# A change to a kernel

A Trainium2 kernel in raw Bass. Each change is traced through the code before it is run; then its result is given, and at the end why.

## The inputs

From the reference program:

~~~python
D_MODEL = 1024
BATCH = 1
SEQ = 256
DEPTH = 2
DEC_BATCH = 8
DEC_SEQ = 4
PAST_LEN = 256
PAGE_SIZE = 128
POOL_WIDTH = D_MODEL // 4
POOL_WINDOWS = (2, 4, 8, 16)
POOL_GROUPS = len(POOL_WINDOWS)
POOL_GROUP_WIDTH = POOL_WIDTH // POOL_GROUPS
POOL_BUF = max(POOL_WINDOWS) - 1
CONV_WIDTH = D_MODEL // 4
CONV_K = 31
CONV_BUF = CONV_K - 1
ATT_HEADS = 4
ATT_HEAD_DIM = D_MODEL // 8
ATT_WIDTH = ATT_HEADS * ATT_HEAD_DIM
ROT_DIM = ATT_HEAD_DIM // 4
ROPE_THETA = 500000.0
MOBA_BLOCK = 256
MOBA_TOPK = 3
MOBA_QUERY_ROWS = 128
MIX_WIDTH = POOL_WIDTH + CONV_WIDTH + ATT_WIDTH
IN_WIDTH = POOL_WIDTH + 2 * CONV_WIDTH + 3 * ATT_WIDTH
N_MEM = 256
MEM_HEADS = 4
MEM_HEAD_DIM = D_MODEL // MEM_HEADS
D_FF = ((8 * D_MODEL // 3 + 127) // 128) * 128
EPS = 1e-6
kernel_name = 'hybrid_pool_conv_moba_decoder_step'
~~~

The reference program's inputs, by name, type and shape:

~~~text
x_prompt: float32 [1, 256, 1024]
x_sample: float32 [8, 4, 1024]
cache_att_k: float32 [2, 20, 128, 4, 128]
cache_att_v: float32 [2, 20, 128, 4, 128]
cache_mem_k: float32 [2, 8, 256, 4, 256]
cache_mem_v: float32 [2, 8, 256, 4, 256]
state_pool: float32 [2, 8, 15, 256]
state_conv: float32 [2, 8, 30, 256]
page_table: int32 [8, 2]
mem_prompt: float32 [1, 256, 1024]
ln_ffn1: float32 [2, 1024]
w_ffn1_in: float32 [2, 1024, 5632]
w_ffn1_out: float32 [2, 2816, 1024]
ln_mix: float32 [2, 1024]
w_in: float32 [2, 1024, 2304]
pool_w: float32 [2, 4, 64, 64]
pool_scale: float32 [2, 256]
conv_dw_w: float32 [2, 31, 256]
conv_dw_b: float32 [2, 256]
conv_ln_g: float32 [2, 256]
conv_ln_b: float32 [2, 256]
conv_pw_w: float32 [2, 256, 256]
conv_pw_b: float32 [2, 256]
att_q_norm: float32 [2, 128]
att_k_norm: float32 [2, 128]
w_out: float32 [2, 1024, 1024]
ln_cross: float32 [2, 1024]
ln_mem: float32 [2, 1024]
w_cq: float32 [2, 1024, 1024]
w_ckv: float32 [2, 1024, 2048]
cq_norm: float32 [2, 256]
ck_norm: float32 [2, 256]
w_co: float32 [2, 1024, 1024]
ln_ffn2: float32 [2, 1024]
w_ffn2_in: float32 [2, 1024, 5632]
w_ffn2_out: float32 [2, 2816, 1024]
~~~

## The kernel

This version passes the check below. Parts that the changes do not touch are left out, as marked.

~~~python
from contextlib import ExitStack
import numpy as np
import concourse.bass as bass
from concourse import mybir
F32 = mybir.dt.float32
F32R = mybir.dt.float32r
I32 = mybir.dt.int32
ACT = mybir.ActivationFunctionType
ALU = mybir.AluOpType
AX = mybir.AxisListType
P = 128
D_MODEL, SEQ, DEPTH, SAMPLES, NEW, PAST, PAGE = 1024, 256, 2, 8, 4, 256, 128
TS = SAMPLES * NEW
T = SEQ + TS
KD = D_MODEL // P
D_FF = ((8 * D_MODEL // 3 + 127) // 128) * 128
KF = D_FF // P
POOL_W, CONV_W, HEADS, DH = 256, 256, 4, 128
ATT_W = HEADS * DH
WINDOWS = (2, 4, 8, 16)
PBUF, CONV_K = max(WINDOWS) - 1, 31
CBUF = CONV_K - 1
N_MEM, MDH = 256, 256
PAGES = PAST // PAGE
ROPE_DIM, THETA = DH // 4, 500000.0
# ... lines 26 to 30 left out
SHIFTS, LANES = 4, 32
TAP_GROUPS = (CONV_K + SHIFTS - 1) // SHIFTS
BLOCKS = CONV_W // LANES
XS = SEQ + SHIFTS * (TAP_GROUPS - 1)
COLS = {}
# ... lines 36 to 39 left out
N_CONST = _at
# ... lines 41 to 48 left out
EARLY_PARAMS = ("ln_ffn1", "ln_mix", "ln_cross", "ln_mem", "ln_ffn2")
# ... lines 50 to 61 stand in the diff
_u = _t = 0
for _name, _nu, _nt in (("f1in", KF, KF), ("f1out", 12, 4), ("win", 9, 0),
# ... lines 64 to 67 left out
        UNITS[_name] = _u
    TURNS.setdefault(_name, []).extend(range(_t, _t + _nt))
# ... lines 70 to 76 stand in the diff
FIRST = 0
WIN_USED = {2: 8, 4: 9}
WIN_TURN = {0: 0, 1: 1, 6: 2, 7: 3, 8: 4}
CKV_USED = 10
USED = 26
UNIT = 2048
OUT_PARTS = (8, 8, KF - 16)
def shape_constants():
# ... lines 85 to 96 left out
    inv, first = np.zeros((P, 2), np.float32), np.zeros((P, 2, max(WINDOWS)), np.float32)
    for g, win in enumerate(WINDOWS):
# ... lines 99 to 103 left out
    half = ROPE_DIM // 2
# ... lines 105 to 116 left out
def trunk_kernel(nc, a, o):
    with ExitStack() as ctx:
# ... lines 119 to 128 left out
        raw = sb("raw_weights", [2, UNIT])
        w_hi = sb("w_hi", [2, UNIT], F32R)
        w_lo = sb("w_lo", [2, UNIT], F32R)
        x = sb("x_residual", [KD, T])
        const = sb("shape_consts", [N_CONST])
# ... lines 134 to 145 left out
        pages = nc.alloc_sbuf_tensor_at("pages", [1, SAMPLES * PAGES], I32, offset=region(SAMPLES * PAGES))
# ... lines 147 to 159 left out
        y_hi = at("y_hi", [KD, T], F32R, y_at)
        y_lo = at("y_lo", [KD, T], F32R, y_at + 4 * KD * T)
# ... lines 162 to 169 left out
        norm_r = sb("norm_r", [T])
        kv_at = region(2 * 2048)
        mem_kv = at("mem_kv", [2, 2, D_MODEL], F32, kv_at)
        att_kv = at("att_kv", [2, PAGES, ATT_W], F32, kv_at)
        rows_in = at("rows_in", [2, 2, D_MODEL], F32, kv_at)
# ... lines 175 to 177 left out
        conv_acc = at("conv_acc", [2, T], F32, kv_at + 8192 + 16 * T)
# ... lines 179 to 193 left out
        g_hi = at("g_hi", [KF, T], F32R, arena)
        g_lo = at("g_lo", [KF, T], F32R, arena + 4 * KF * T)
# ... lines 196 to 203 left out
        v_t = az("v_t", [HEADS, T])
# ... lines 205 to 223 left out
        y_rows = at("y_rows", [3, D_MODEL], F32, y_at)
        assert cursor[0] <= nc.sbuf_usable_end, (cursor[0], nc.sbuf_usable_end)
        G = ctx.enter_context(nc.psum_tensor("pairs", [P, 2, 2, 512], F32))
        M = ctx.enter_context(nc.psum_tensor("fixed", [P, 4, 512], F32))
        SCORES, STAT, OUTS, NEWS, CX_OUTS = 0, 1, 2, 3, 1
        CONV_SUMS = (STAT, OUTS)
        def sem(name):
            return ctx.enter_context(nc.semaphore(name))
        raw_landed = [sem(f"raw_landed{i}") for i in range(2)]
        hi_ready, lo_ready, unit_used = sem("hi_ready"), sem("lo_ready"), sem("unit_used")
        acc_ready, acc_free = sem("acc_ready"), sem("acc_free")
        ident_landed, const_landed, rows_landed, pages_landed = (sem(n) for n in ("ident_landed", "const_landed", "rows_landed", "pages_landed"))
# ... lines 236 to 241 stand in the diff
        sq_ready, stat_ready, root_ready, h_ready = (sem(n) for n in ("sq_ready", "stat_ready", "root_ready", "h_ready"))
        gate_scaled, silu_ready, g_ready = sem("gate_scaled"), sem("silu_ready"), sem("g_ready")
        x_rounded, m_rounded = sem("x_rounded"), sem("m_rounded")
        gate_ready, zsq_ready, rq_ready, z_normed, z_done = (
            sem(n) for n in ("gate_ready", "zsq_ready", "rq_ready", "z_normed", "z_done"))
        mixer_idle, mixer_params, states_in = sem("mixer_idle"), sem("mixer_params"), sem("states_in")
# ... lines 248 to 263 left out
        conv_done, ln_sum, ln_centred, ln_sq, ln_var, ln_root, ln_out, conv_silu = (
            sem(n) for n in ("conv_done", "ln_sum", "ln_centred", "ln_sq", "ln_var", "ln_root", "ln_out", "conv_silu"))
        y_ready, m_ready, mk_sq, mk_root, mk_ready = (
            sem(n) for n in ("y_ready", "m_ready", "mk_sq", "mk_root", "mk_ready"))
        rows_ready, sample_rows_ready, final_landed = sem("rows_ready"), sem("sample_rows_ready"), sem("final_landed")
        final_turned = sem("final_turned")
# ... lines 270 to 278 left out
        def par(L, name, k=0):
            r = PROWS[name][0] + k
            return prm_all[:, L, r:r + 1]
# ... lines 282 to 301 left out
        def spread_q(dve, att):
            for d in range(1 if att else 2):
                src = (M[:, :, 0:TS].rearrange("p h (b t) -> p b h t", t=NEW) if att else
                       ap(z, d * T + SEQ, [[NEW, SAMPLES], [2 * T, HEADS], [1, NEW]]))
                last = dve.tensor_copy(diagonal(d), src)
# ... lines 307 to 313 left out
        def normalise_probs(dve, L, exp_sem, exp_value, tile, parts, done):
            dve.wait_ge(exp_sem, exp_value)
            dve.reciprocal(sm(48, 8), sm(24, 8))
            dve.drain()
# ... lines 318 to 338 stand in the diff
                    m, q = divmod(prev - UNITS[name], 3)
# ... lines 340 to 351 left out
        def by_quadrants(u):
            return 2 <= u % N_UNITS - UNITS["win"] <= 5
        def parts(u, half, n):
# ... lines 355 to 365 stand in the diff
                if UNITS[f] <= u < UNITS[f] + 12:
                    return OUT_PARTS[(u - UNITS[f]) % 3]
            return 8
# ... lines 369 to 376 stand in the diff
            return att_h[:, slot - 4] if slot >= 4 else (att_v2 if slot >= 2 else att_kv)[:, slot % 2]
# ... lines 378 to 432 left out
        def _(sp):
# ... lines 434 to 437 left out
            for half, (x_sem, w_sem) in enumerate(((x_first_landed, first_half_landed), (x_landed, raw_landed[0]))):
                s, k = slice(half * D_MODEL // 2, (half + 1) * D_MODEL // 2), slice(half * KD // 2, (half + 1) * KD // 2)
                sp.dma_start(rows_in[:, 0, :, s], x_rows[:, :, s]).then_inc(x_sem, 16)
                if half == 0:
                    sp.dma_start(x_sample_rows, a["x_sample"].rearrange("b t d -> (b t) d")).then_inc(x_sem, 16)
                for g in range(2):
                    sp.dma_start(first_raw[:, k, g, :], first_in[:, k, g, :]).then_inc(w_sem, 16)
# ... lines 445 to 469 stand in the diff
                    for n, nk in enumerate(OUT_PARTS):
                        load(L, 0, UNITS[name] + 3 * m + n, v[L, m, :, 8 * n:8 * n + nk, :], nk)
            def win(L):
                by_cols = a["w_in"].rearrange("l (k p) (m c) -> l m p k c", p=P, c=256)
                for n, (kind, m) in enumerate(WIN_UNITS):
                    if kind == "cols":
                        load(L, 0, UNITS["win"] + n, by_cols[L, m])
                    else:
                        c0 = 3 * 256 + (ATT_W if kind == "k" else 0)
                        rows = a["w_in"][L, 4 * m * P:4 * (m + 1) * P, c0:c0 + ATT_W].rearrange("(k p) c -> p k c", p=P)
                        load(L, 0, UNITS["win"] + n, rows, c=ATT_W)
# ... lines 481 to 483 left out
                    load(L, 0, UNITS[name] + n, v[L, m])
# ... lines 485 to 500 stand in the diff
                ffn_in(L, "f1in", a["w_ffn1_in"])
# ... lines 502 to 504 left out
                for n in range(2):
# ... lines 506 to 514 stand in the diff
                    rows, cols = slice(4 * (n % 2) * P, 4 * (n % 2 + 1) * P), slice(n // 2 * 512, (n // 2 + 1) * 512)
                    load(L, 0, UNITS["ckv"] + n, a["w_ckv"][L, rows, cols].rearrange("(k p) c -> p k c", p=P), c=512)
# ... lines 517 to 529 stand in the diff
            pool.memset(eps, EPS).then_inc(fills_done, 1)
            pool.memset(diag[:, :, :, :], 0.0).then_inc(fills_done, 1)
            pool.memset(pool_w[:, :, :], 0.0).then_inc(fills_done, 1)
            pool.wait_ge(pages_landed, 16)
            load_params(pool, LATE_PARAMS, rows_landed)
# ... lines 535 to 541 stand in the diff
                    return pool.tensor_tensor(out, a, b, ALU.add)
# ... lines 543 to 545 left out
                first = cc("inv_first").rearrange("p (c t) -> p c t", c=2)[:, c, :]
# ... lines 547 to 591 left out
                for name, tile in (("att_k", k_tok), ("att_v", v_tok)):
# ... lines 593 to 623 left out
        def _(act):
            def copy(out, in_):
# ... lines 626 to 632 stand in the diff
                else:
# ... lines 634 to 651 stand in the diff
                act.activation(norm_r[:, :], M[:, STAT, 0:T], ACT.Sqrt, bias=eps, scale=1.0 / D_MODEL).then_inc(root_ready, 1)
            def ffn(L, first, fin, fout):
# ... lines 654 to 665 left out
                after = (L, 1) if fout == "f1out" else (L + 1, 0)
# ... lines 667 to 674 left out
                if fout == "f1out":
                    split(L, 0, u0 + 12)
                elif L + 1 < DEPTH:
# ... lines 678 to 683 stand in the diff
            def memory_squares():
                act.wait_ge(mem_landed, 16)
# ... lines 686 to 688 left out
                act.activation(sm(3, 2), sm(1, 2), ACT.Sqrt, bias=eps, scale=1.0 / D_MODEL).then_inc(mem_sq, 1)
# ... lines 690 to 706 stand in the diff
                    copy(out, G[:, t % 2, 0, :]).then_inc(kt_half, 1)
                def att_keys(b):
# ... lines 709 to 711 left out
                    act.wait_ge(acc_ready, passed(L, 0, t))
# ... lines 713 to 841 left out
                for j in range(2):
# ... lines 843 to 846 left out
                    act.wait_ge(acc_ready, passed(L, 0, t))
                    copy(y_hi[:, 4 * j:4 * j + 4, 0:SEQ].rearrange("p (e k) t -> p e k t", e=2),
                         G[:, t % 2, :, :].rearrange("p e (k t) -> p e k t", k=2)).then_inc(cx_hi, 1)
                for n in range(4):
                    split(L, 0, UNITS["co"] + n + 1)
                    if n > 0:
                        norm_in(L, 3, n - 1)
                norm_in(L, 3, 3)
                ffn(L, 1, "f2in", "f2out")
            sample_rows(3)
        @block.vector
        def _(dve):
            def tt(out, in0, in1, op):
                return dve.tensor_tensor(out, in0, in1, op)
            def stt(out, in0, scalar, in1, op0, op1):
                return dve.scalar_tensor_tensor(out, in0, scalar, in1, op0, op1)
            def split(L, i, u, halves=range(2)):
                n = chunks_of(u) * 128
# ... lines 865 to 872 stand in the diff
                    if k < n and items[k][0] is not None:
                        items[k][0]()
                    if 1 <= k <= n:
                        _, src, hi, lo = items[k - 1]
                        dve.tensor_copy(hi, src)
                    if k >= 2:
                        _, src, hi, lo = items[k - 2]
# ... lines 880 to 883 left out
            def norm_in(L, n, m):
                rows_lo(L, n, m)
                if m > 0:
                    squares_sum(L, n, m)
            def rows_lo(L, n, m):
                for k in (2 * m, 2 * m + 1):
                    dve.wait_ge(x_rounded, L * 32 + 8 * n + k + 1)
                    stt(h_lo[:, k, :], x[:, k, :], par(L, NORMS[n], k), h_hi[:, k, :].bitcast(F32), ALU.mult, ALU.subtract).then_inc(h_ready, 1)
# ... lines 892 to 902 left out
            def scaled(out, in_):
                return tt(out, in_, ap(norm_r, 0, [[0, 2], [1, T]]), ALU.mult)
            def free(ins):
                return ins.then_inc(acc_free, 1)
            def acc(L, t, i=0):
                dve.wait_ge(acc_ready, passed(L, i, t))
                return G[:, t % 2, :, :]
            def residual(L, t, m, scale):
                pair = acc(L, t)
                free(stt(x[:, 2 * m:2 * m + 2, :], pair[:, :, 0:T], scale, x[:, 2 * m:2 * m + 2, :], ALU.mult, ALU.add))
            def ffn(L, which, fin, fout):
# ... lines 914 to 934 left out
                after = (L, 1) if fout == "f1out" else (L + 1, 0)
                for m in range(4):
                    for n in range(3 * m + 1, 3 * m + 4):
# ... lines 938 to 941 left out
                        if m > 0 and n == 3 * m + 1:
                            if after[0] < DEPTH:
                                norm_in(*after, m - 1)
                            else:
                                final_rows(m - 1)
                        if L == 0 and fout == "f1out" and n == 2:
# ... lines 948 to 958 stand in the diff
                dve.drain()
                for c in range(2):
                    dve.tensor_scalar(rows_in[:, 1, c, :], rows_in[:, 1, c, :], sm(3 + c), None, ALU.mult).then_inc(mem_norm, 1)
# ... lines 962 to 965 left out
            def final_rows(m):
                dve.wait_ge(final_turned, m + 1)
                dve.tensor_copy(y_rows[:, 0:2, 2 * m * P:2 * (m + 1) * P], M[:, 2 * (m % 2), :].rearrange("p (c d) -> p c d", c=2)
                                ).then_inc(rows_ready, 1)
            dve.sem_inc(acc_free, 2)
# ... lines 971 to 976 stand in the diff
                    ins = dve.tensor_copy(x[:, :, SEQ:T], bank[:, 0:KD * TS].rearrange("p (k t) -> p k t", k=KD))
                elif n == 5:
# ... lines 979 to 982 left out
                if n == 4:
# ... lines 984 to 991 stand in the diff
                    for m in range(2, 4):
                        rows_lo(L, 0, m)
# ... lines 994 to 996 left out
                dve.wait_ge(const_landed, 16)
# ... lines 998 to 1011 left out
                free(dve.drain())
                dve.memset(tap_cols[P - LANES:P, (TAP_GROUPS - 1) * BLOCKS:], 0.0)
                def unit_lo(n):
                    split(L, 0, UNITS["win"] + n + 1)
                    if n == 0:
                        norm_root(L, 1)
# ... lines 1018 to 1025 stand in the diff
                dve.drain()
# ... lines 1027 to 1032 left out
                for c in range(2):
                    last = dve.tensor_copy(conv_new(c)[:, :, CBUF:], fresh[:, 2 + c, :].rearrange("p (b t) -> p b t", b=SAMPLES))
# ... lines 1035 to 1078 left out
                tt(rope_tmp[:, :, :], M[:, 0:2, 0:T], sin2, ALU.mult)
                dve.drain()
# ... lines 1081 to 1093 stand in the diff
                    out = ap(probs, 2 * j * 384, [[384, 2], [256, 2], [1, P]])
                    tt(out, blocks, causal4, ALU.add)
# ... lines 1096 to 1104 left out
                for c in range(2):
                    last = stt(conv_acc[:, c, :], M[:, STAT, 0:T], -1.0 / CONV_W, conv_acc[:, c, :], ALU.mult, ALU.add)
                last.then_inc(ln_centred, 1)
                def value_tokens(c):
                    n = P if c < 2 else TS
                    dve.tensor_copy(v_tok[0:n, c, :], acc(L, TURNS["tok"][c])[0:n, 1, :]).then_inc(toks_taken, 1)
                def tokens_free(c):
                    dve.wait_ge(keys_taken, L * 3 + c + 1)
                    free(dve.drain())
# ... lines 1114 to 1116 left out
                tt(sprobs[:, PAST:], M[:, NEWS, 0:TS], cc("own"), ALU.add)
                dve.drain()
# ... lines 1119 to 1129 stand in the diff
                dve.wait_ge(s_turned, L * 2 + 1)
                spread_p(dve)
                dve.tensor_copy(new_probs_t[0:TS, :], M[0:TS, SCORES, PAST:PAST + ROWS]).then_inc(s_probs_t, 1)
                value_tokens(2)
# ... lines 1134 to 1149 stand in the diff
                free(dve.tensor_copy(pstate[0:CBUF, 1, :], pair[0:CBUF, 1, 256:512]))
# ... lines 1151 to 1269 left out
                def prompt_rows(j):
                    pair = acc(L, TURNS["cx_o"][j]).rearrange("p e (k t) -> p e k t", k=2)
                    hi = y_hi[:, 4 * j:4 * j + 4, 0:SEQ].rearrange("p (e k) t -> p e k t", e=2)
                    lo = y_lo[:, 4 * j:4 * j + 4, 0:SEQ].rearrange("p (e k) t -> p e k t", e=2)
                    dve.wait_ge(cx_hi, L * 2 + j + 1)
                    free(tt(lo, pair, hi.bitcast(F32), ALU.subtract))
                    return dve.drain()
# ... lines 1277 to 1294 left out
        def _(pe):
            def mm(out, lhsT, rhs, start=True, stop=True, **kw):
                return pe.matmul(out, lhsT, rhs, start=start, stop=stop, **kw)
# ... lines 1298 to 1300 left out
            def unit(L, i, u, pair, rhs, first=True, last=True, nk=8, k0=0, tokens=T, wait=None):
                for k in range(nk):
                    if k % (nk // 2) == 0:
                        pe.wait_ge(lo_ready, half_value(L, i, u, k // (nk // 2)) + 4)
                    if wait is not None:
                        wait(k0 + k)
                    r_hi, r_lo = rhs(k0 + k)
# ... lines 1308 to 1316 stand in the diff
                for k in range(2):
                    ins = mm(M[:, STAT, 0:T], ones[:, :], x_squares[:, k, :], k == 0, k == 1)
# ... lines 1319 to 1323 left out
            def ffn(L, which, n, fin, fout):
                def pair_in(i):
                    for j in range(2):
                        pair = take(L, TURNS[fin][j], i)
                        unit(L, i, UNITS[fin] + j, pair, h, wait=h_wait(L, n))
# ... lines 1329 to 1332 left out
                    pair_in(i)
# ... lines 1334 to 1339 stand in the diff
                        if q == 0 and m > 0 and fout == "f2out" and L + 1 == DEPTH:
# ... lines 1341 to 1348 stand in the diff
                pe.wait_ge(mem_norm, 2)
# ... lines 1350 to 1354 left out
            def final_turn(L, m):
                pe.wait_ge(acc_free, passed(L, 0, TURNS["f2out"][m]))
                if m > 1:
                    pe.wait_ge(rows_ready, m - 1)
                    pe.wait_ge(sample_rows_ready, m - 1)
                for c in range(3):
                    n = P if c < 2 else TS
                    for e in range(2):
                        at_e = (c % 2) * 2 * P + e * P
                        ins = turn(M[0:n, 2 * (m % 2) + c // 2, at_e:at_e + P], x[:, 2 * m + e, c * P:c * P + n])
                ins.then_inc(final_turned, 1)
# ... lines 1366 to 1389 left out
            for L in range(DEPTH):
# ... lines 1391 to 1404 left out
                def win(n):
                    pair = take(L, TURNS["win"][WIN_TURN[n]])
                    unit(L, 0, UNITS["win"] + n, pair, h, wait=h_wait(L, 1))
                    if n == 0:
                        norm(L, 1)
                def four_chunks(n, banks, first):
                    u = UNITS["win"] + n
                    for k in range(4):
                        if k % 2 == 0:
                            pe.wait_ge(lo_ready, half_value(L, 0, u, k // 2) + 4)
                        r_hi, r_lo = h(k + (0 if first else 4))
# ... lines 1416 to 1424 stand in the diff
                    for hd in range(HEADS):
                        ins = mm(M[head_rows(hd), SCORES, 0:PAST], diag[:, 0, b * HEADS + hd, :], att_kt[:, b % 2, hd, :],
                                 b == 0, b == SAMPLES - 1, skip_group_check=True)
# ... lines 1428 to 1438 stand in the diff
                    att_turned(b + 2)
                win(0)
# ... lines 1441 to 1461 left out
                pe.wait_ge(z_normed, L + 1)
# ... lines 1463 to 1470 stand in the diff
                        for hd in range(HEADS):
# ... lines 1472 to 1504 left out
                att_scores(SAMPLES - 2)
# ... lines 1506 to 1513 stand in the diff
                        hd = 2 * j + e
                        turn(pair[:, e, 0:P], probs[:, hd, 0:P])
# ... lines 1516 to 1521 stand in the diff
                ins.then_inc(ln_var, 1)
# ... lines 1523 to 1603 left out
                def ckv(n):
# ... lines 1605 to 1607 left out
                    for k in range(4):
                        if k % 2 == 0:
                            pe.wait_ge(lo_ready, half_value(L, 0, u, k // 2) + 4)
                        s = slice(k * 512, (k + 1) * 512)
                        row, first, last = 4 * (n % 2) + k, n % 2 == 0 and k == 0, n % 2 == 1 and k == 3
# ... lines 1613 to 1621 stand in the diff
                    for half in range(2):
                        pair = take(L, TURNS["mem_k"][2 * b + half])
                        for q in range(4):
                            for c in range(2):
                                hd = 4 * half + q
                                col = 256 * (q % 2) + P * c
# ... lines 1628 to 1755 left out
    ins = {key[3:]: nc.dram_tensor(key, a.shape, _mybir.dt.from_np(a.dtype), kind="ExternalInput").ap() for key, a in arrays.items()}
# ... lines 1757 to 1760 left out
~~~

## The check

Each version is built for the chip and then run in the instruction-level simulator with its race detector on. The run must end, and the outputs must be finite and agree with the reference within bounds. A version can fail by a data race, a semaphore race, a deadlock, NaN or inf, wrong values, a read of memory that it has not written, or a refusal by the build. The simulator fills memory that was never written with NaN and refuses most reads of bytes that still belong to an earlier tile.

## Change 1, to the kernel above

~~~diff
--- before.py
+++ after.py
@@ -50,12 +50,12 @@
 LATE_PARAMS = tuple(_n for _n in PROWS if _n not in EARLY_PARAMS)
 N_EARLY = sum(PROWS[_n][1] for _n in EARLY_PARAMS)
 N_LATE = N_PROWS - N_EARLY
-START_ORDER = (5, 0, 1, 4, 2, 3)
+START_ORDER = (5, 0, 4, 1, 2, 3)
 CX_ORDER = []
 for _n in range(4):
     CX_ORDER += ["mem_k"] * 4
 CX_ORDER += ["mkt", "mkt", "cx_s", "cx_s", "cx_pt", "cx_pt", "cx_o", "cx_o"]
-MIX_ORDER = (["state_in"] + ["win"] * 2 + ["q", "k"] + ["win", "win", "att_k", "win", "att_k"] + ["att_s"] * 2 + ["att_k"] * 6
+MIX_ORDER = (["state_in"] + ["win"] * 2 + ["q", "k"] + ["win", "win", "att_k", "att_k", "win"] + ["att_s"] * 2 + ["att_k"] * 6
              + ["att_pt"] * 2 + ["tok"] * 3 + ["pool", "state_out"] + ["att_o"] * 2 + ["pw"])
 WIN_UNITS = (("cols", 1), ("cols", 2), ("q", 0), ("q", 1), ("k", 0), ("k", 1), ("cols", 0), ("cols", 7), ("cols", 8))
 UNITS, TURNS = {}, {}
@@ -70,7 +70,6 @@
     _u += _nu
     _t += _nt
 N_UNITS = _u
-RING_UNITS = N_UNITS + N_UNITS % 2
 N_TURNS = _t
 assert N_TURNS % 2 == 0
 QUADS = ATT_W // 128
@@ -236,6 +235,7 @@
         mem_turned, mem_taken = sem("mem_turned"), sem("mem_taken")
         act_rows_landed = sem("act_rows_landed")
         mem_landed, x_landed = sem("mem_landed"), sem("x_landed")
+        last_summed, last_added = sem("last_summed"), sem("last_added")
         x_first_landed, first_half_landed = sem("x_first_landed"), sem("first_half_landed")
         fills_done, start_turned, start_taken = sem("fills_done"), sem("start_turned"), sem("start_taken")
         mem_sq, mem_norm = sem("mem_squared"), sem("mem_normed_s")
@@ -318,21 +318,23 @@
             for h in range(HEADS):
                 for c, s in enumerate(parts):
                     dve.tensor_scalar(tile[:, h, s], tile[:, h, s], sm(48 + 2 * h + c), None, ALU.mult).then_inc(done, 1)
+        def slot(L, u):
+            return (u + L * N_UNITS) % 2
         def raw_value(L, i, u):
-            per_layer = RING_UNITS // 2 - (u % 2) * (RING_UNITS - N_UNITS)
-            return 32 * (L * per_layer + i + u // 2 + 1)
+            past = sum((N_UNITS + 1 - slot(l, slot(L, u))) // 2 for l in range(L))
+            return 32 * (past + i + u // 2 + 1)
         def half_value(L, i, u, half):
-            return L * (2 * RING_UNITS) + i * 4 + (2 * u + half + 1)
-        def half_inc(u, half):
-            return 1 + (2 * (RING_UNITS - N_UNITS) if (u == N_UNITS - 1 and half) else 0)
+            return L * (2 * N_UNITS) + i * 4 + (2 * u + half + 1)
         def turn_value(L, i, t):
             return L * N_TURNS + i * 2 + (t + 1)
         def passed(L, i, t):
             return turn_value(L, i, t) + 2
         def release(u):
             prev = u - 2
-            if prev < 0:
+            if prev == -1:
                 return "turn", -1
+            if prev < -1:
+                return "unit", CKV_USED + 8 + 7 - USED
             for name in UNITS:
                 nu = {"f1out": 12, "f2out": 12}.get(name)
                 if nu and UNITS[name] <= prev < UNITS[name] + nu:
@@ -355,11 +357,11 @@
             if not by_quadrants(u):
                 return [slice(half * n, half * n + n)]
             return [slice(half * n + k * ATT_W, half * n + (k + 1) * ATT_W) for k in range(2)]
-        def loaded(tile, u, s):
-            cols = tile[:, u % 2, s]
+        def loaded(tile, L, u, s):
+            cols = tile[:, slot(L, u), s]
             return cols.rearrange("p (h j r) -> p h j r", h=HEADS, j=QUADS) if by_quadrants(u) else cols
-        def laid_out(tile, u, s):
-            cols = tile[:, u % 2, s]
+        def laid_out(tile, L, u, s):
+            cols = tile[:, slot(L, u), s]
             return cols.rearrange("p (j h r) -> p h j r", h=HEADS, j=QUADS) if by_quadrants(u) else cols
         def chunks_of(u):
             for f in ("f1out", "f2out"):
@@ -369,8 +371,14 @@
         def kv_slot(n):
             return n % 2 + (2 if n >= SAMPLES and n % 4 >= 2 else 0)
         def page_slot(n):
-            if n >= SAMPLES + 4:
+            if n in (6, 7):
+                return n
+            if SAMPLES <= n < SAMPLES + 2:
+                return 6 + n - SAMPLES
+            if SAMPLES + 4 <= n < SAMPLES + 6:
                 return n - SAMPLES
+            if SAMPLES + 6 <= n:
+                return n % 2
             return kv_slot(n)
         def page_tile(n):
             slot = page_slot(n)
@@ -445,25 +453,25 @@
             def load(L, i, u, src, nk=8, gates=False, c=256):
                 sp.wait_ge(lo_ready, half_value(L, i, u, 1))
                 sp.sem_inc(sp_passed, 1)
-                dst = raw[:, u % 2, 0:nk * 256]
+                dst = raw[:, slot(L, u), 0:nk * 256]
                 if gates:
                     dst = dst.rearrange("p (k g c) -> p k g c", g=2, c=P)
                     for g in range(2):
-                        sp.dma_start(dst[:, :, g, :], src[:, :, g, :]).then_inc(raw_landed[u % 2], 16)
+                        sp.dma_start(dst[:, :, g, :], src[:, :, g, :]).then_inc(raw_landed[slot(L, u)], 16)
                 else:
-                    sp.dma_start(dst.rearrange("p (k c) -> p k c", c=c), src).then_inc(raw_landed[u % 2], 32)
+                    sp.dma_start(dst.rearrange("p (k c) -> p k c", c=c), src).then_inc(raw_landed[slot(L, u)], 32)
             def ffn_in(L, name, w):
                 v = w.rearrange("l (k p) (g m c) -> l m p k g c", p=P, g=2, c=P)
                 for j in range(2):
                     if L > 0 or UNITS[name] + j > 0:
                         load(L, FIRST, UNITS[name] + j, v[L, j], gates=True)
-                if L == 0 and name == "f1in":
-                    sp.dma_start(const[:, P:], a["shape_constants"][:, P:]).then_inc(const_landed, 16)
-                    sp.dma_start(rows_in[:, 1, :, :], a["mem_prompt"].rearrange("o (c p) d -> p (o c) d", p=P)).then_inc(mem_landed, 16)
-                    sp.dma_start(pages[:, :], a["page_table"].rearrange("(o b) c -> o (b c)", o=1)).then_inc(pages_landed, 16)
                 with sp.Fori(1, KF // 2) as i:
                     for j in range(2):
                         load(L, i, UNITS[name] + j, v[L, i * 2 + j], gates=True)
+                if L == 0 and name == "f1in":
+                    sp.dma_start(rows_in[:, 1, :, :], a["mem_prompt"].rearrange("o (c p) d -> p (o c) d", p=P)).then_inc(mem_landed, 16)
+                    sp.dma_start(const[:, P:], a["shape_constants"][:, P:]).then_inc(const_landed, 16)
+                    sp.dma_start(pages[:, :], a["page_table"].rearrange("(o b) c -> o (b c)", o=1)).then_inc(pages_landed, 16)
             def ffn_out(L, name, w):
                 v = w.rearrange("l (k p) (m c) -> l m p k c", p=P, c=256)
                 for m in range(4):
@@ -485,16 +493,16 @@
             def cached_pages(L, order):
                 of = None
                 for n in order:
-                    b = n - SAMPLES
                     if n % SAMPLES != of:
                         of = n % SAMPLES
                         numbers = page_numbers(sp, of)
-                    if b < 2:
-                        sp.wait_ge(acc_ready, passed(L, 0, TURNS["att_k"][n - 2]))
-                    elif b < 4:
+                    if n in (6, 7, SAMPLES + 4, SAMPLES + 5):
+                        sp.wait_ge(acc_ready, passed(L, 0, TURNS["win"][WIN_TURN[8]]))
+                    elif n in (SAMPLES + 2, SAMPLES + 3):
                         sp.wait_ge(score_done, L * (2 * SAMPLES) + SAMPLES)
                     else:
-                        sp.wait_ge(acc_ready, passed(L, 0, TURNS["win"][WIN_TURN[8]]))
+                        last = {SAMPLES: 6, SAMPLES + 1: 7, SAMPLES + 6: 4, SAMPLES + 7: 5}.get(n, n - 2)
+                        sp.wait_ge(acc_ready, passed(L, 0, TURNS["att_k"][last]))
                     sp.sem_inc(sp_passed, 1)
                     load_pages(sp, L, n, numbers)
             for L in range(DEPTH):
@@ -506,9 +514,9 @@
                     load(L, 0, UNITS["wout"] + n, by_cols[L, n])
                 if L == 0:
                     sp.wait_ge(pages_landed, 16)
-                cached_pages(L, (2,))
+                cached_pages(L, (2, 3))
                 load(L, 0, UNITS["wout"] + 2, by_cols[L, 2])
-                cached_pages(L, (3, 4, 12, 5, 13, 6, 14, 7, 15, 8, 9, 10, 11))
+                cached_pages(L, (6, 7, 4, 12, 5, 13, 14, 15, 8, 9, 10, 11))
                 load(L, 0, UNITS["wout"] + 3, by_cols[L, 3])
                 square(L, "cq", a["w_cq"], range(4))
                 for n in range(8):
@@ -517,13 +525,18 @@
                 square(L, "co", a["w_co"], range(4))
                 ffn_in(L, "f2in", a["w_ffn2_in"])
                 ffn_out(L, "f2out", a["w_ffn2_out"])
-            for m in range(4):
+            def prompt_rows(s):
+                sp.dma_start(o["y_prompt"].rearrange("o (c p) d -> p (o c) d", p=P)[:, :, s], y_rows[:, 0:2, s]).then_inc(final_landed, 16)
+            for m in range(3):
                 s = slice(2 * m * P, 2 * (m + 1) * P)
                 sp.wait_ge(rows_ready, m + 1)
-                sp.dma_start(o["y_prompt"].rearrange("o (c p) d -> p (o c) d", p=P)[:, :, s], y_rows[:, 0:2, s]).then_inc(final_landed, 16)
+                prompt_rows(s)
                 sp.wait_ge(sample_rows_ready, m + 1)
                 sp.dma_start(o["y_sample"].rearrange("b t d -> (b t) d")[:, s], y_rows[0:TS, 2, s]).then_inc(final_landed, 16)
-            sp.wait_ge(final_landed, 128)
+            for e in range(2):
+                sp.wait_ge(rows_ready, 4 + e)
+                prompt_rows(slice((6 + e) * P, (7 + e) * P))
+            sp.wait_ge(final_landed, 144)
         @block.gpsimd
         def _(pool):
             pool.memset(ones[:, :], 1.0).then_inc(fills_done, 1)
@@ -535,7 +548,7 @@
             pool.dma_start(o["s_pool"][:, :, 0:PBUF - NEW, :], a["state_pool"][:, :, NEW:PBUF, :]).then_inc(carry_landed, 16)
             pool.dma_start(o["s_conv"][:, :, 0:CBUF - NEW, :], a["state_conv"][:, :, NEW:CBUF, :]).then_inc(carry_landed, 16)
             pool.wait_ge(fills_done, 4)
-            pool.wait_ge(start_taken, 6)
+            pool.wait_ge(start_taken, 4)
             pool.wait_ge(const_landed, 16)
             def pooling(c):
                 def add(out, a, b):
@@ -626,7 +639,7 @@
                 return act.activation(out, in_, ACT.Copy)
             def split(L, i, u, base=0):
                 n = chunks_of(u) * 128
-                act.wait_ge(raw_landed[u % 2], raw_value(L, i, u))
+                act.wait_ge(raw_landed[slot(L, u)], raw_value(L, i, u))
                 kind, n_before = release(u)
                 if kind == "turn":
                     act.wait_ge(acc_ready, passed(L, i, n_before))
@@ -634,18 +647,20 @@
                     act.wait_ge(unit_used, L * USED + n_before + 1)
                 for half in range(2):
                     for s in parts(u, half, n):
-                        last = copy(laid_out(w_hi, u, s), loaded(raw, u, s))
-                    last.then_inc(hi_ready, half_inc(u, half))
+                        last = copy(laid_out(w_hi, L, u, s), loaded(raw, L, u, s))
+                    last.then_inc(hi_ready, 1)
             NORMS = ("ln_ffn1", "ln_mix", "ln_cross", "ln_ffn2")
             def norm_in(L, n, m):
-                if n == 0 and L == 0:
-                    act.wait_ge(start_taken, (4, 4, 5, 6)[m])
-                elif n == 0:
+                if n == 0:
                     act.wait_ge(acc_free, passed(L - 1, 0, TURNS["f2out"][m]))
                 else:
                     act.wait_ge(acc_free, passed(L, 0, TURNS[("", "f1out", "wout", "co")[n]][m]))
+                rows_hi(L, n, m)
+                rows_squared(m)
+            def rows_hi(L, n, m):
                 for k in (2 * m, 2 * m + 1):
                     act.activation(h_hi[:, k, :], x[:, k, :], ACT.Copy, scale=par(L, NORMS[n], k)).then_inc(x_rounded, 1)
+            def rows_squared(m):
                 act.activation(x_squares[:, 2 * m:2 * m + 2, :], x[:, 2 * m:2 * m + 2, :], ACT.Square).then_inc(sq_ready, 1)
             def norm_root(L, n):
                 act.wait_ge(stat_ready, L * 4 + n + 1)
@@ -678,6 +693,12 @@
                     split(L + 1, 0, 0)
                 if after[0] < DEPTH:
                     norm_in(*after, 3)
+                else:
+                    s = slice(6 * P, 8 * P)
+                    act.wait_ge(final_turned, 5)
+                    copy(y_rows[0:TS, 2, s], M[0:TS, 3, 0:2 * P]).then_inc(sample_rows_ready, 1)
+                    act.wait_ge(sample_rows_ready, 4)
+                    act.dma_start(o["y_sample"].rearrange("b t d -> (b t) d")[:, s], y_rows[0:TS, 2, s]).then_inc(final_landed, 16)
             def sample_rows(m):
                 act.wait_ge(final_turned, m + 1)
                 copy(y_rows[0:TS, 2, 2 * m * P:2 * (m + 1) * P], M[0:TS, 2 * (m % 2) + 1, 0:2 * P]).then_inc(sample_rows_ready, 1)
@@ -690,17 +711,29 @@
             load_params(act, EARLY_PARAMS, act_rows_landed)
             act.wait_ge(fills_done, 4)
             copy(sm(95), eps)
+            def first_weights(half, landed, value):
+                act.wait_ge(landed, value)
+                s = slice(half * UNIT // 2, (half + 1) * UNIT // 2)
+                copy(w_hi[:, 0, s], raw[:, 0, s]).then_inc(hi_ready, 1)
+            def first_rows(n):
+                at_n = START_ORDER.index(n)
+                act.wait_ge(start_turned, at_n + 1)
+                copy(x[:, 2 * n:2 * n + 2, 0:SEQ], M[:, at_n % 4, :].rearrange("p (k t) -> p k t", k=2))
+                act.drain()
             for L in range(DEPTH):
                 if L == 0:
+                    first_weights(0, first_half_landed, 32)
+                    act.wait_ge(start_taken, 3)
+                    rows_hi(L, 0, 0)
+                    first_rows(1)
+                    rows_hi(L, 0, 1)
+                    first_weights(1, raw_landed[0], raw_value(L, 0, 0))
+                    first_rows(2)
+                    rows_hi(L, 0, 2)
+                    act.wait_ge(start_taken, 4)
+                    rows_hi(L, 0, 3)
                     for m in range(4):
-                        if m % 2 == 0:
-                            if m == 0:
-                                act.wait_ge(first_half_landed, 32)
-                            else:
-                                act.wait_ge(raw_landed[0], raw_value(L, 0, 0))
-                            s = slice(m * UNIT // 4, (m + 2) * UNIT // 4)
-                            copy(w_hi[:, 0, s], raw[:, 0, s]).then_inc(hi_ready, half_inc(0, m // 2))
-                        norm_in(L, 0, m)
+                        rows_squared(m)
                 ffn(L, 0, "f1in", "f1out")
                 def key_half(L, t, n, out):
                     act.wait_ge(acc_ready, passed(L, 0, t))
@@ -865,8 +898,8 @@
                 for half in halves:
                     dve.wait_ge(hi_ready, half_value(L, i, u, half))
                     for s in parts(u, half, n):
-                        last = tt(laid_out(w_lo, u, s), loaded(raw, u, s), laid_out(w_hi, u, s).bitcast(F32), ALU.subtract)
-                    last.then_inc(lo_ready, half_inc(u, half))
+                        last = tt(laid_out(w_lo, L, u, s), loaded(raw, L, u, s), laid_out(w_hi, L, u, s).bitcast(F32), ALU.subtract)
+                    last.then_inc(lo_ready, 1)
             def hi_lo(items, done, first_step=None):
                 n = len(items)
                 for k in range(n + 2):
@@ -948,11 +981,25 @@
                             memory_scaled()
                         if L == 0 and fout == "f1out" and n == 5:
                             memory_taken()
-                    residual(L, TURNS[fout][m], m, 0.5)
+                    if m < 3 or after[0] < DEPTH:
+                        residual(L, TURNS[fout][m], m, 0.5)
                 if after[0] < DEPTH:
                     norm_in(*after, 3)
                 else:
-                    final_rows(3)
+                    last_rows(L)
+            def last_rows(L):
+                pair = G[:, TURNS["f2out"][3] % 2, :, :]
+                for e in range(2):
+                    if e == 0:
+                        dve.wait_ge(last_summed, 1)
+                    else:
+                        dve.wait_ge(acc_ready, passed(L, 0, TURNS["f2out"][3]))
+                    stt(x[:, 6 + e, :], pair[:, e, 0:T], 0.5, x[:, 6 + e, :], ALU.mult, ALU.add).then_inc(last_added, 1)
+                for e in range(2):
+                    dve.wait_ge(final_turned, 4 + e)
+                    s = slice((6 + e) * P, (7 + e) * P)
+                    at_e = M[:, 2, :].rearrange("p (c e d) -> p c e d", c=2, e=2)[:, :, e, :]
+                    dve.tensor_copy(y_rows[:, 0:2, s], at_e).then_inc(rows_ready, 1)
             def memory_scaled():
                 dve.wait_ge(mem_sq, 1)
                 dve.reciprocal(sm(3, 2), sm(3, 2))
@@ -971,6 +1018,8 @@
             dve.sem_inc(lo_ready, 4)
             dve.sem_inc(mixer_idle, 1)
             for at_n, n in enumerate(START_ORDER):
+                if n in (1, 2):
+                    continue
                 dve.wait_ge(start_turned, at_n + 1)
                 bank = M[:, at_n % 4, :]
                 if n == 4:
@@ -984,8 +1033,8 @@
                     dve.drain()
                     split(0, 0, 0, (0,))
                     rows_lo(0, 0, 0)
-                    rows_lo(0, 0, 1)
             dve.drain()
+            rows_lo(0, 0, 1)
             for L in range(DEPTH):
                 if L == 0:
                     split(L, 0, 0, (1,))
@@ -1018,8 +1067,6 @@
                     dve.drain()
                 def win(n):
                     unit_lo(n)
-                    if n == 8:
-                        dve.wait_ge(acc_free, passed(L, 0, TURNS["att_k"][0]))
                     return acc(L, TURNS["win"][WIN_TURN[n]])
                 free(scaled(conv_a[:, :, :], win(0)[:, :, 0:T]))
                 free(scaled(conv_gate[:, :, :], win(1)[:, :, 0:T]))
@@ -1081,13 +1128,14 @@
                 tt(turned, turned, cos2, ALU.mult)
                 dve.drain()
                 tt(turned, turned, rope_tmp[:, :, :], ALU.add).then_inc(z_done, 1)
-                free(scaled(v_t[:, 2:4, :], win(8)[:, :, 0:T]))
+                split(L, 0, UNITS["wout"], (0,))
+                dve.wait_ge(acc_free, passed(L, 0, TURNS["att_k"][1]))
+                free(scaled(v_t[:, 2:4, :], acc(L, TURNS["win"][WIN_TURN[8]])[:, :, 0:T]))
+                split(L, 0, UNITS["wout"], (1,))
                 dve.wait_ge(sample_turned, L + 1)
                 spread_q(dve, att=True)
                 dve.tensor_copy(sample_qk[:, :, :, :], M[:, :, 0:2 * TS].rearrange("p h (g t) -> p h g t", g=2)).then_inc(q_diag_ready, 1)
                 for j in range(2):
-                    if j == 0:
-                        dve.wait_ge(acc_free, passed(L, 0, TURNS["att_k"][1]))
                     pair = acc(L, TURNS["att_s"][j])
                     blocks = pair.rearrange("p e (n c) -> p e n c", n=2)[:, :, :, 0:P]
                     causal4 = ap(const, COLS["causal"][0], [[0, 2], [0, 2], [1, P]])
@@ -1119,11 +1167,11 @@
                 dve.tensor_reduce(sm(64), sprobs[:, :], AX.X, ALU.max, negate=True)
                 dve.drain()
                 dve.tensor_scalar(sm(5), sm(64), DH ** -0.5, None, ALU.mult).then_inc(s_bias, 1)
-                value_tokens(0)
                 dve.wait_ge(s_exp, L * 2 + 1)
                 dve.reciprocal(sm(7), sm(6))
                 dve.drain()
                 dve.tensor_scalar(sprobs[:, :], sprobs[:, :], sm(7), None, ALU.mult).then_inc(s_probs, 1)
+                value_tokens(0)
                 tokens_free(0)
                 value_tokens(1)
                 tokens_free(1)
@@ -1134,16 +1182,15 @@
                 tokens_free(2)
                 dve.wait_ge(ln_root, L + 1)
                 dve.reciprocal(norm_r[:, :], norm_r[:, :])
-                dve.drain()
-                for c in range(2):
-                    last = stt(conv_acc[:, c, :], conv_acc[:, c, :], par(L, "conv_ln_g", c), norm_r[:, :], ALU.mult, ALU.mult)
-                last.then_inc(ln_out, 1)
                 pair = acc(L, TURNS["pool"][0])
                 dve.wait_ge(y_rounded, L * 4 + 2)
                 for c in range(2):
                     last = stt(y_lo[:, c, :], pair[:, c, 0:T], par(L, "pool_scale", c), y_hi[:, c, :].bitcast(F32), ALU.mult, ALU.subtract
                                ).then_inc(y_ready, 1)
                 free(dve.drain())
+                for c in range(2):
+                    last = stt(conv_acc[:, c, :], conv_acc[:, c, :], par(L, "conv_ln_g", c), norm_r[:, :], ALU.mult, ALU.mult)
+                last.then_inc(ln_out, 1)
                 pair = acc(L, TURNS["state_out"][0])
                 dve.tensor_copy(sstate[0:TS, :], pair[0:TS, 0, :])
                 dve.tensor_copy(pstate[0:PBUF, 0, :], pair[0:PBUF, 1, 0:256])
@@ -1308,9 +1355,9 @@
                     for m in range(2):
                         s = slice((2 * k + m) * P, (2 * k + m + 1) * P)
                         out = pair[:, m, 0:tokens]
-                        mm(out, w_hi[:, u % 2, s], r_hi, first and k == 0, False)
-                        mm(out, w_hi[:, u % 2, s], r_lo, False, False)
-                        ins = mm(out, w_lo[:, u % 2, s], r_hi, False, last and k == nk - 1)
+                        mm(out, w_hi[:, slot(L, u), s], r_hi, first and k == 0, False)
+                        mm(out, w_hi[:, slot(L, u), s], r_lo, False, False)
+                        ins = mm(out, w_lo[:, slot(L, u), s], r_hi, False, last and k == nk - 1)
                 return ins.then_inc(acc_ready if last else unit_used, 1)
             def norm(L, n):
                 pe.wait_ge(sq_summed, L * 4 + n + 1)
@@ -1334,6 +1381,9 @@
                 for m in range(4):
                     pair = take(L, TURNS[fout][m])
                     for q, nk in enumerate(OUT_PARTS):
+                        if q == 2 and m == 3 and fout == "f2out" and L + 1 == DEPTH:
+                            last_unit(L, pair, nk, 8 * q)
+                            continue
                         unit(L, 0, UNITS[fout] + 3 * m + q, pair, lambda k: (g_hi[:, k, :], g_lo[:, k, :]),
                                    q == 0, q == 2, nk, 8 * q,
                                    wait=(lambda k: pe.wait_ge(g_ready, L * (2 * KF) + which * KF + k + 1)) if m == 0 else None)
@@ -1341,8 +1391,30 @@
                             final_turn(L, m - 1)
                         if q == 0 and m == 1 and fout == "f1out" and L == 0:
                             memory_turn()
-                if fout == "f2out" and L + 1 == DEPTH:
-                    final_turn(L, 3)
+            def last_unit(L, pair, nk, k0):
+                u = UNITS["f2out"] + 11
+                for m in range(2):
+                    for k in range(nk):
+                        if m == 0 and k % (nk // 2) == 0:
+                            pe.wait_ge(lo_ready, half_value(L, 0, u, k // (nk // 2)) + 4)
+                        s = slice((2 * k + m) * P, (2 * k + m + 1) * P)
+                        out = pair[:, m, 0:T]
+                        mm(out, w_hi[:, slot(L, u), s], g_hi[:, k0 + k, :], False, False)
+                        mm(out, w_hi[:, slot(L, u), s], g_lo[:, k0 + k, :], False, False)
+                        ins = mm(out, w_lo[:, slot(L, u), s], g_hi[:, k0 + k, :], False, k == nk - 1)
+                    if m == 0:
+                        ins.then_inc(last_summed, 1)
+                ins.then_inc(acc_ready, 1)
+                for e in range(2):
+                    pe.wait_ge(last_added, e + 1)
+                    if e == 0:
+                        pe.wait_ge(rows_ready, 2)
+                        pe.wait_ge(sample_rows_ready, 2)
+                    for c in range(3):
+                        n = P if c < 2 else TS
+                        at_e = (c % 2) * 2 * P + e * P
+                        ins = turn(M[0:n, 2 + c // 2, at_e:at_e + P], x[:, 6 + e, c * P:c * P + n])
+                    ins.then_inc(final_turned, 1)
             def turn(out, in_, n=P):
                 return pe.transpose(out, in_, ident[0:n, 0:n])
             def memory_turn():
@@ -1416,9 +1488,9 @@
                         for j in range(QUADS):
                             out = banks[j]
                             s = slice((QUADS * k + j) * P, (QUADS * k + j + 1) * P)
-                            mm(out, w_hi[:, u % 2, s], r_hi, first and k == 0, False)
-                            mm(out, w_hi[:, u % 2, s], r_lo, False, False)
-                            ins = mm(out, w_lo[:, u % 2, s], r_hi, False, not first and k == 3)
+                            mm(out, w_hi[:, slot(L, u), s], r_hi, first and k == 0, False)
+                            mm(out, w_hi[:, slot(L, u), s], r_lo, False, False)
+                            ins = mm(out, w_lo[:, slot(L, u), s], r_hi, False, not first and k == 3)
                     ins.then_inc(unit_used if first else acc_ready, 1)
                 def att_scores(b):
                     pe.wait_ge(kt_whole, L * SAMPLES + b + 1)
@@ -1428,11 +1500,12 @@
                     ins.then_inc(score_done, 1)
                 def att_turned(b):
                     pair = take(L, TURNS["att_k"][b])
+                    tile = page_tile(b)
                     pe.wait_ge(kv_sem(False, b), kv_value(L, False, b))
                     for hd in range(HEADS):
                         for c in range(PAGES):
                             col = 256 * (hd % 2) + P * c
-                            ins = turn(pair[:, hd // 2, col:col + P], att_kv[:, b % 2, c, hd * P:(hd + 1) * P])
+                            ins = turn(pair[:, hd // 2, col:col + P], tile[:, c, hd * P:(hd + 1) * P])
                     ins.then_inc(acc_ready, 1)
                 def att_keys(b):
                     att_scores(b)
@@ -1463,8 +1536,8 @@
                 for g in range(2):
                     ins = mm(M[:, g, 0:T], cc("swap"), z[:, QUADS * g, :])
                 ins.then_inc(rope_turned, 1)
+                att_turned(1)
                 win(8)
-                att_turned(1)
                 pe.wait_ge(z_done, L * 2 + 1)
                 for g in range(2):
                     for j in range(QUADS):
@@ -1506,8 +1579,7 @@
                 for hd in range(HEADS):
                     ins = mm(M[head_rows(hd), NEWS, 0:TS], sample_qk[:, hd, 0, :], sample_qk[:, hd, 1, :])
                 ins.then_inc(news_done, 1)
-                att_scores(SAMPLES - 1)
-                for j in range(2):
+                def probs_turned(j):
                     pair = take(L, TURNS["att_pt"][j])
                     pe.wait_ge(p_probs, L * 16 + 4 * j + 4)
                     for e in range(2):
@@ -1516,6 +1588,9 @@
                         turn(pair[:, e, P:2 * P], probs[:, hd, P:2 * P])
                         ins = turn(pair[:, e, 2 * P:3 * P], probs[:, hd, 2 * P:3 * P])
                     ins.then_inc(acc_ready, 1)
+                probs_turned(0)
+                att_scores(SAMPLES - 1)
+                probs_turned(1)
                 pe.wait_ge(ln_sq, L + 1)
                 for c in range(2):
                     ins = mm(M[:, STAT, 0:T], ones[:, :], conv_sq[:, c, :], c == 0, c == 1)
@@ -1613,9 +1688,9 @@
                         for c in range(2):
                             tok = slice(c * P, (c + 1) * P)
                             out = M[:, 2 + c, :]
-                            mm(out, y_hi[:, row, tok], w_hi[:, u % 2, s], first, False)
-                            mm(out, y_hi[:, row, tok], w_lo[:, u % 2, s], False, False)
-                            ins = mm(out, y_lo[:, row, tok], w_hi[:, u % 2, s], False, last)
+                            mm(out, y_hi[:, row, tok], w_hi[:, slot(L, u), s], first, False)
+                            mm(out, y_hi[:, row, tok], w_lo[:, slot(L, u), s], False, False)
+                            ins = mm(out, y_lo[:, row, tok], w_hi[:, slot(L, u), s], False, last)
                     ins.then_inc(unit_used, 1)
                 def mem_keys(b):
                     pe.wait_ge(kv_sem(True, b), kv_value(L, True, b))
~~~

### Trace

1. Inventory, in diff order.
   - `START_ORDER` swaps 1 and 4. `MIX_ORDER` puts the second `att_k` turn before the last `win` turn. `RING_UNITS` goes.
   - New semaphores `last_summed`, `last_added`. `slot(L, u)` replaces `u % 2` for raw, w_hi and w_lo; `raw_value`, `half_value` and `release` are rewritten and `half_inc` removed.
   - `page_slot` gets new slots for 6..9, 14, 15; `cached_pages` gets new waits and order.
   - The const, memory and page-table loads move behind the sp loop. The final stores are split; the `final_landed` target becomes 144.
   - pool waits `start_taken` 4. ACT copies rows from the start banks in `first_rows(1)` and `first_rows(2)`, squares later, and stores the last sample rows.
   - DVE: `last_rows`, the start loop, the win 8 order, `value_tokens(0)` and `ln_out` positions.
   - PE: `last_unit`, `att_turned` through `page_tile`, `att_turned(1)` before `win(8)`, `probs_turned`.

2. Ring. KF = 22, and the units add up to 22+12+9+4+4+8+4+22+12 = 97 if every group has its visible size. Layer 1, unit 0 gets slot 1; `past` for slot 1 is (98-1)//2 = 48, the odd units of layer 0. Slot 0 gives 49. The load waits for `lo_ready` 194+2 = 196; layer 0 unit 95 leaves 4+192 = 196, and it is the previous user of slot 1. This agrees.

3. `release`. Layer 1 unit 1 follows unit 96, the end of turn -1: right. Unit 0 follows unit 95, partial unit index 10+8+7 = 25, so the wait is 26-1+1 = 26. For i > 0 and u = 0 this wait would be too weak. Does that occur? ACT splits unit 0 ahead (`split(L + 1, 0, 0)`), and `co` ends by splitting unit 0 of `f2in`, so the loop appears to split u+1 and u+2. The loop lines are left out; no fault is shown.

4. Start. at_n: 5→bank 0, 0→1, 4→2, 1→3, 2→0, 3→1. DVE takes 5, 0, 4, 3, four increments. ACT waits for 3 before `rows_hi(0,0,0)`: n=0, samples and parameters are in. `first_rows(1)` waits for `start_turned` 4 and reads bank 3; `first_rows(2)` waits for 5 and reads bank 0. DVE `split(0,0,0,(0,))` needs `hi_ready` 1, which ACT gives first; `rows_lo(0,0,1)` comes after the loop and needs `x_rounded` 4, which ACT gives without needing DVE's n=3. No cycle. `x_rounded` still counts k in order.

5. Mixer turns. DVE waits for `acc_free` of `att_k[1]` before it frees win 8, which is the turn just before win 8 in the new order, and PE issues `att_turned(1)` before `win(8)` to match. `att_turned(1)` does not depend on win 8. The ACT lines that free `att_k` are left out; nothing printed makes a cycle.

6. Pages. Slots 6, 7 hold keys 6, 7, then values 8, 9 after `att_k[6]`, `att_k[7]`. Values 14, 15 go to slots 0, 1 after `att_k[4]`, `att_k[5]`. Keys 2..5 wait for n-2. Slots 4..7 wait for win 8's turn, the last reader of h. 10 and 11 still wait for eight scores. Reads use `page_tile`. `kv_sem` and `kv_value` are left out; within each slot the load order stays ascending in n.

7. PE `last_unit`: nk = 6, halves at k = 0 and 3, both waited for in m = 0. The group stays open from q = 0, 1. DVE reads `pair[:, 0]` while PE writes `pair[:, 1]`; each is a 2 KiB bank, so they are apart. `last_summed` 1 then `acc_ready` cover the two reads.

8. The turns behind it. For e = 0 PE writes `M[:, 2, ...]` and bank 3, then increments `final_turned` to 4. For e = 1 it waits only for `last_added` 2 and writes bank 2 at `at_e` = 128 and 384. DVE adds both halves first, so `last_added` is 2 before or about when `final_turned` reaches 4. It then waits for 4+0 and copies the e = 0 columns out of bank 2. Is this copy ordered with PE's e = 1 transposes? `rows_ready` is waited for only at e = 0, value 2. Nothing orders them: one bank, all quadrants, a TensorE write beside a VectorE read. The Trainium skill on PSUM says such a pair raises `PSUM_COLLISION` even for disjoint columns. The old `final_turn` incremented once, after all six transposes, so it had no such overlap.

9. The last sample rows. ACT's new branch waits for `final_turned` 5, copies `M[0:TS, 3, 0:2 * P]` to `y_rows[0:TS, 2, 768:1024]`, waits for `sample_rows_ready` 4 and issues the DMA that reads these bytes. Is that the last ACT write to them? After the layer loop the kernel has `sample_rows(3)`, and no hunk touches it: the hunk at old 690 ends with offset 33 and the next, old 865 to new 898, has the same offset. `sample_rows(3)` waits for `final_turned` 4, already met, and writes `y_rows[0:TS, 2, 768:1024]` again. No wait on `final_landed` separates it from ACT's DMA. The engine writes bytes that an in-flight DMA reads. The values are equal, but the accesses are unordered.

10. Counts at the end: three prompt and three sample stores, two more prompt stores and ACT's one make 9, 9*16 = 144, so sp's wait ends. `rows_ready` reaches 5 and the waits are for 4 and 5. No hang here.

11. Remaining DVE moves: `ln_out` now follows `free(dve.drain())`, which also covers the reciprocal of `norm_r`. `value_tokens(0)` later only delays its turn. PE's `probs_turned(0)` before `att_scores(7)` needs `p_probs` only; no printed cycle.

12. Weighing. Ring, start and page changes close as far as printed. Two unordered pairs stand at the tail of layer 1: bank 2 between PE's e = 1 transposes and DVE's e = 0 copy, and `y_rows` between ACT's DMA and the surviving `sample_rows(3)`. Both arise on the ordinary schedule and neither has a closing wait. The forecast is a data race.

Verdict before the run: it fails with a data race (chance of passing: 6 in 100).

### Result

The version failed with a data race.

~~~text
PsumBankConflict: PSUM bank conflict (core 0): PE WRITE(fixed) and the earlier DVE READ(fixed) both use PSUM bank 6, partitions 0-31, and nothing orders them: the earlier instruction is DVE instruction #1247 and engine PE is only synchronized with DVE instructions through #1246.
Prior Instruction I-4910 : DVE TensorCopy wait:S[final_turned]>=4 out=[dt.float32@y_rows_127_set+768:[[3072, 128], [1024, 2], [1, 128]]] in=[dt.float32@fixed_set+1024:[[2048, 128], [256, 2], [1, 128]]]  update:S[rows_ready]++1
Current Instruction I-12797 :  PE Matmult wait:S[last_added]>=2 out=[dt.float32@fixed_set+1152:[[2048, 128], [1, 128]]] in=[dt.float32@shape_consts_53_set:[[1251, 128], [1, 128]], dt.float32@x_residual_52_set+2016:[[2304, 128], [1, 128]]] start_tensor_calc=True stop_tensor_calc=True is_transpose=True tile_size=(128, 128) tile_position=(0, 0) 
~~~

## Trying a fix

Step 8 found it: DVE #1247 is the e = 0 copy behind `final_turned` 4, and PE, synchronized through #1246, enters e = 1 on `last_added` 2 alone. PSUM bank 6 is `M[:, 2]`. A PE wait for `rows_ready` 4 supplies the missing order. Step 9's surviving `sample_rows(3)` goes too.

~~~diff
--- before.py
+++ after.py
@@ -887,5 +887,4 @@
                 norm_in(L, 3, 3)
                 ffn(L, 1, "f2in", "f2out")
-            sample_rows(3)
         @block.vector
         def _(dve):
@@ -1411,4 +1410,6 @@
                         pe.wait_ge(rows_ready, 2)
                         pe.wait_ge(sample_rows_ready, 2)
+                    else:
+                        pe.wait_ge(rows_ready, 4)
                     for c in range(3):
                         n = P if c < 2 else TS
~~~

`final_rows` gives `rows_ready` 3 and the e = 0 copy makes it 4, needing only `final_turned` 4, which PE has already given, so no cycle arises. The new ACT branch already writes the last sample rows and counts `sample_rows_ready` to 4, likely after three left-out calls; dropping the second write leaves its DMA alone with the bytes. `final_landed` stays at 144. A fault elsewhere that this one hid is the remaining risk. Chance of passing: 87 in 100.

The patched version passed the check.

The run confirms the patch as a whole in the simulator; the patched version was not run on a chip. It cures the fault and gives up the overlap of the e = 0 copy with PE's e = 1 turns, the one into bank 3 included. Giving each e its own bank for the prompt rows, one that no other engine uses meanwhile, would also keep this pair apart. The copy needs more than `final_turned` 4: `last_summed` and `acc_ready` come first, both from PE. The `sample_rows(3)` hunk was not tested alone.

## Why change 1 failed

The deciding rule stands in both the message and the Trainium skill's page on PSUM: engines must be kept apart by bank and 32-partition quadrant, not by address. Before the change, `final_turn` alternated its banks by `m % 2` and, for m > 1, waited for `rows_ready` m - 1 before it wrote a pair of banks again.

A chip would be harmed when the accesses overlap: the skill reports status 1004 and mostly wrong data for colliding reads. This kernel was not run on one.

The trace in hindsight. The forecast of a data race was right, and step 8 decided it.

False is step 11: `probs_turned(0)` "needs `p_probs` only"; it first calls `take(L, TURNS["att_pt"][j])`, whose lines are left out.

Steps 3, 5 and 6 rested partly on left-out lines (the split loop, the ACT frees, `kv_sem` and `kv_value`). The patched version keeps those changes and passed with them, in the simulator.

Step 9's second fault, the surviving `sample_rows(3)` after ACT's DMA, did not show in the failing run, which stopped at the bank conflict. The patched version lacks that call, so no run shows whether the check would have reported it.

To carry over. When one PSUM production step is split so that a reader on another engine starts on its first part, check that the later part writes another bank or only other 32-partition quadrants, or waits for that read; disjoint columns of one bank in the same quadrants do not suffice.
